# A change to a kernel

A Trainium2 kernel in Tile for eight cores. Each change is traced through the code before it is run; then its result is given, and at the end why.

## The inputs

From the reference program:

~~~python
D_MODEL = 1024
BATCH = 1
SEQ = 512
DEPTH = 1
CHUNK = 128
RET_HEADS = 4
RET_DK = 128
RET_DV = 256
RET_QK_W = RET_HEADS * RET_DK
RET_V_W = RET_HEADS * RET_DV
SGU_GROUPS = 4
SGU_W = 1024
SGU_GW = SGU_W // SGU_GROUPS
D_FF = 2816
CONV_W = 3
ROPE_BASE = 10000.0
EPS = 1e-6
IN_SPLITS = (RET_QK_W, RET_QK_W, RET_V_W, RET_V_W, SGU_W, SGU_W, D_MODEL, D_MODEL)
IN_W = sum(IN_SPLITS)
kernel_name = "hybrid_retention_sgu_convffn_block"
_drawn_inputs = setup_float32
def setup_float32(seed: int = 0) -> dict:
    key = jax.random.key(0)
    ks = jax.random.split(key, 20)
    f32 = jnp.float32
    nrm = lambda k, shape, s: jax.random.normal(k, shape, f32) * s
    gamma0 = 1.0 - 2.0 ** (-5.0 - np.arange(RET_HEADS, dtype=np.float32))
    logit0 = jnp.asarray(np.log(gamma0) - np.log1p(-gamma0), f32)
    return {
        "x": nrm(ks[0], (BATCH, SEQ, D_MODEL), 1.0),
        "g_pre_mix": 1.0 + nrm(ks[1], (D_MODEL,), 0.05),
        "w_in": nrm(ks[2], (D_MODEL, IN_W), D_MODEL ** -0.5),
        "ret_decay_logit": logit0[None, :] + nrm(ks[3], (2, RET_HEADS), 0.1),
        "sgu_ln_g": 1.0 + nrm(ks[4], (SGU_W,), 0.05),
        "sgu_ln_b": nrm(ks[5], (SGU_W,), 0.02),
        "w_spatial": nrm(ks[6], (SGU_GROUPS, CHUNK, CHUNK), CHUNK ** -0.5),
        "b_spatial": nrm(ks[7], (SGU_GROUPS, CHUNK), 0.02),
        "w_ret_o": nrm(ks[8], (RET_V_W, D_MODEL), RET_V_W ** -0.5),
        "w_sgu_o": nrm(ks[9], (SGU_W, D_MODEL), SGU_W ** -0.5),
        "w_out": nrm(ks[10], (D_MODEL, D_MODEL), D_MODEL ** -0.5),
        "g_post_mix": 1.0 + nrm(ks[11], (D_MODEL,), 0.05),
        "g_pre_ffn": 1.0 + nrm(ks[12], (D_MODEL,), 0.05),
        "w_up": nrm(ks[13], (D_MODEL, 2 * D_FF), D_MODEL ** -0.5),
        "conv_w": nrm(ks[14], (CONV_W, 2 * D_FF), CONV_W ** -0.5),
        "conv_b": nrm(ks[15], (2 * D_FF,), 0.02),
        "w_down": nrm(ks[16], (D_FF, D_MODEL), D_FF ** -0.5),
        "g_post_ffn": 1.0 + nrm(ks[17], (D_MODEL,), 0.05),
    }
def setup_float32(seed=0):
    import zlib
    import numpy as np
    out = dict(_drawn_inputs(seed))
    spreads = {}
    factors = {'sgu_ln_b': 4.193, 'b_spatial': 4.633, 'conv_b': 3.396}
    for name, (base, spread) in spreads.items():
        noise = np.random.default_rng([zlib.crc32(name.encode()), seed]).standard_normal(out[name].shape)
        drawn = base * np.exp(spread * noise) if base else spread * noise
        out[name] = __import__('jax').numpy.asarray(drawn.astype(out[name].dtype))
    for name, factor in factors.items():
        out[name] = (out[name] * factor).astype(out[name].dtype)
    return out
def setup_inputs():
    return {k: jnp.asarray(v).astype(jnp.bfloat16) for k, v in setup_float32(0).items()}
~~~

## The kernel

This version passes the check below.

~~~python
import math
import numpy as np
import ml_dtypes
import concourse.bass as bass
import concourse.tile as tile
from concourse import mybir
BF = mybir.dt.bfloat16
F32 = mybir.dt.float32
AF = mybir.ActivationFunctionType
OP = mybir.AluOpType
P = 128
S = 512
D = 1024
NCORE = 8
T = S // NCORE
FF = 2816
FFC = FF // NCORE
EPS = 1e-6
ALL8 = ("core_a", "core_b", "hbm")
PAIR = ("core_a", "core_b")
def input_shard_spec():
    return {
        "x": (None, ALL8, None),
        "ret_decay_logit": (None, PAIR),
        "sgu_ln_g": (ALL8,),
        "sgu_ln_b": (ALL8,),
        "w_spatial": (PAIR, None, None),
        "b_spatial": (PAIR, None),
    }
def _rope_tables():
    half = 64
    inv = (1.0 / (10000.0 ** (np.arange(half, dtype=np.float32) / half))).astype(np.float32)
    ang = np.arange(S, dtype=np.float32)[None, :] * inv[:, None]
    cos, sin = np.cos(ang), np.sin(ang)
    c = np.concatenate([cos, cos], 0)
    s = np.concatenate([sin, -sin], 0)
    return np.concatenate([c, s], 1).astype(ml_dtypes.bfloat16)
def kernel(tc: tile.TileContext, ins: dict, outs: list) -> None:
    nc = tc.nc
    out = outs[0]
    x = ins["x"]
    w_in = ins["w_in"]
    V, A, G, PE = nc.vector, nc.scalar, nc.gpsimd, nc.tensor
    ident_d = nc.inline_tensor(np.eye(P, dtype=ml_dtypes.bfloat16), name="ident_const")
    rope_d = nc.inline_tensor(_rope_tables(), name="rope_const")
    pid = nc.partition_id(engines=[mybir.EngineType.SP, mybir.EngineType.Activation])
    head = pid // 2
    with (
        tc.tile_pool(name="w", bufs=1) as wp,
        tc.tile_pool(name="wk", bufs=2) as wk,
        tc.tile_pool(name="ps", bufs=6, space=bass.MemoryType.PSUM) as pp,
        tc.tile_pool(name="pst", bufs=2, space=bass.MemoryType.PSUM) as pt,
    ):
        def after(load, dep):
            tc.add_manual_dep(load.ins, dep.ins.name, mybir.DependencyInfo(mybir.DependencyClass.Sync, mybir.DependencyReason.DATA), reason="load pacing")
        def psum(name):
            return pp.tile([P, 512], F32, name=name, tag="ps")
        KT = [(0, 128), (128, 128), (256, 96)]
        HALF = 4 * T
        def pair(name, shape_src, shape_dst, dt=BF):
            return wp.tile(shape_src, dt, name=name + "_src"), wp.tile(shape_dst, dt, name=name + "_dst")
        eh = [pair(f"eh{i}", [P, HALF], [P, 8, HALF]) for i in range(2)]
        e0 = pair("e0", [P, 8], [P, 8, 8], F32)
        e1a = pair("e1a", [P, 8, T], [P, 8, T])
        e1b = pair("e1b", [P, 8, 2 * T], [P, 8, 2 * T])
        e1g = pair("e1g", [P, 8, 2 * T], [P, 8, 2 * T])
        e3 = [pair(f"e3{i}", [P, HALF], [P, 8, HALF]) for i in range(2)]
        e4 = [pair(f"e4{i}", [n, 8, T], [n, 8, T]) for i, (o, n) in enumerate(KT)]
        e5 = [pair(f"e5{i}", [P, 256], [P, 8, 256]) for i in range(2)]
        every = [*eh, e0, e1a, e1b, e1g, *e3, *e4, *e5]
        ENG = mybir.EngineType
        with tc.collective(
            replica_groups=[list(range(8))],
            shared_outs=[d[:] for _, d in every],
            sems=len(every),
        ) as cc, tc.manual_schedule(engines={ENG.Activation, ENG.SP, ENG.DVE, ENG.PE, ENG.Pool}):
            slot = {id(p[1]): i for i, p in enumerate(every)}
            GATHER, SCATTER = dict(repeat="R p c -> S p R c"), dict(rearrange="R p S c -> S p R c")
            def exchange(p, how):
                sem = cc.sems[slot[id(p[1])]]
                inc = cc.remote_dma_broadcast_einops(p[1][:], p[0][:], remote_sem=sem, **how)
                trig = cc.last_trigger
                cc.wait_inc(sem, inc, acquire=[p[1][:]])
                return trig
            ones = wp.tile([P, P], BF, name="ones")
            V.memset(ones[:], 1.0)
            warm = wp.tile([P, S], BF, name="warm")
            V.memset(warm[:], 0.0)
            eps_t = wp.tile([P, 1], F32, name="eps_t")
            V.memset(eps_t[:], EPS)
            one_t = wp.tile([P, 1], F32, name="one_t")
            V.memset(one_t[:], 1.0)
            on256 = wp.tile([P, P], BF, name="on256")
            V.memset(on256[:], 1.0 / 256)
            mh = wp.tile([P, 4], F32, name="mh")
            V.memset(mh[:], -0.5)
            identf = wp.tile([P, P], F32, name="identf")
            def warm_pe(n):
                pw = psum("pw")
                for _ in range(n):
                    PE.matmul(pw[:], ones[:], warm[:], start=True, stop=True)
            lgt = wp.tile([P, 2], BF, name="lgt")
            ident = wp.tile([P, P], BF, name="ident")
            rows = wp.tile([8, P], BF, name="rows")
            rows2 = wp.tile([24, P], BF, name="rows2")
            rope = wp.tile([P, 2 * S], BF, name="rope")
            wsp = wp.tile([P, P], BF, name="wsp")
            lnrow = wp.tile([2, P], BF, name="lnrow")
            bsp = wp.tile([P, P], BF, name="bsp")
            xown = wp.tile([T, D], BF, name="xown")
            cvrow = wp.tile([4, 2, FFC], BF, name="cvrow")
            dif = wp.tile([P, 896], F32, name="dif")
            A.preload_act_table_set("natural_log_exp_and_others")
            nc.sync.dma_start(xown[:], x[0, :, :])
            wbig = {n: wk.tile([P, 8, D], BF, name=n + "_sb", tag="W", bufs=4) for n in ("w_sgu_o", "w_ret_o", "w_out")}
            wv = {n: ins[n].rearrange("(k p) n -> p k n", p=P) for n in wbig}
            nc.sync.dma_start(rows[:], ins["g_pre_mix"][:].rearrange("(k p) -> k p", p=P))
            nc.sync.dma_start(wbig["w_sgu_o"][:, 0:2, :], wv["w_sgu_o"][:, 0:2, :])
            nc.scalar.dma_start(ident[:], ident_d[:, :])
            nc.scalar.dma_start(lgt[:], ins["ret_decay_logit"].rearrange("t o -> (t o)").partition_broadcast(P))
            G.iota(dif[:], [[1, 896]], base=-384, channel_multiplier=-1, allow_small_or_imprecise_dtypes=True)
            for i, n in enumerate(("g_post_mix", "g_pre_ffn", "g_post_ffn")):
                G.dma_start(rows2[i * 8:(i + 1) * 8, :], ins[n][:].rearrange("(k p) -> k p", p=P))
            loads = []
            def load(o, i, ahead=3, gate=None):
                d = nc.sync.dma_start(o, i)
                if gate is not None:
                    after(d, gate)
                if len(loads) >= ahead:
                    after(d, loads[-ahead])
                loads.append(d)
                return d
            win_v = w_in.rearrange("(k p) n -> p k n", p=P)
            offs = [4096 + pid * P, 1024 + pid * P, 512 + head * P, head * P, 3072 + pid * P, 2048 + pid * P]
            wt = wp.tile([P, 8, 2 * P], BF, name="wt_svv")
            wb = [wp.tile([P, 8, P], BF, name=f"wb{b}") for b in range(2, 6)]
            for b in range(2):
                load(wt[:, :, b * P:(b + 1) * P], win_v[:, :, bass.ds(offs[b], P)], 4)
            def rstd(o, i, scale):
                A.activation(o, i, AF.Ln, bias=eps_t[:], scale=scale)
                A.activation(o, o, AF.Exp, scale=-0.5)
            warm_pe(5)
            gcol = wp.tile([P, 4, 8], F32, name="gcol")
            ssx = wp.tile([T, 2], F32, name="ssx")
            rsx = wp.tile([T, 1], F32, name="rsx")
            sqa = wk.tile([T, D], BF, name="sq", tag="big", bufs=6)
            px = pt.tile([P, 8, T], BF, name="px", tag="pt")
            for k in range(8):
                PE.transpose(px[:, k, :], xown[:, k * P:(k + 1) * P], ident[0:T, 0:T])
            pv = pt.tile([P, 8], BF, name="pv", tag="pt")
            PE.transpose(pv[:], rows[:], ident[0:8, 0:8])
            A.activation(sqa[:, 0:512], xown[:, 0:512], AF.Square, accum_out=ssx[:, 0:1])
            V.tensor_tensor_reduce(sqa[:, 512:D], xown[:, 512:D], xown[:, 512:D], 1.0, 0.0, OP.mult, OP.add, accum_out=ssx[:, 1:2])
            V.tensor_tensor(ssx[:, 0:1], ssx[:, 0:1], ssx[:, 1:2], OP.add)
            A.activation(rsx[:], ssx[:, 0:1], AF.Ln, bias=eps_t[0:T, :], scale=1.0 / D)
            A.activation(rsx[:], rsx[:], AF.Exp, scale=-0.5)
            dec = wp.tile([P, 896], F32, name="dec")
            lz = wp.tile([P, 2], F32, name="lz")
            la = wp.tile([P, 2], F32, name="la")
            lg = wp.tile([P, 2], F32, name="lg")
            nlgb = wp.tile([P, 1], F32, name="nlgb")
            dmid = wp.tile([P, 2, P], F32, name="dmid")
            V.tensor_scalar(lz[:], lgt[:], 0.0, None, OP.min)
            V.scalar_tensor_tensor(la[:], lz[:], 2.0, lgt[:], OP.mult, OP.subtract)
            xs = wk.tile([T, D], BF, name="xs", tag="big", bufs=6)
            V.tensor_scalar(xs[:], xown[:], rsx[:, 0:1], None, OP.mult)
            V.tensor_copy(gcol[:, 0, :], pv[:])
            A.activation(la[:], la[:], AF.Exp)
            A.activation(la[:], la[:], AF.Ln, bias=one_t[:], scale=1.0)
            ph = [pp.tile([P, 4, T], BF, name=f"ph{h}", tag="ps") for h in range(2)]
            for k in range(8):
                PE.transpose(ph[k // 4][:, k % 4, :], xs[:, k * P:(k + 1) * P], ident[0:T, 0:T])
            teh = []
            for h in range(2):
                ks = slice(4 * h, 4 * h + 4)
                V.tensor_tensor(eh[h][0][:].rearrange("p (k t) -> p k t", k=4), ph[h][:], gcol[:, 0, ks].unsqueeze(2).broadcast_to([P, 4, T]), OP.mult)
                teh.append(exchange(eh[h], GATHER))
            G.dma_start(wsp[:], ins["w_spatial"][0, :, :])
            G.dma_start(lnrow[0:1, :], ins["sgu_ln_g"][:].unsqueeze(0))
            G.dma_start(lnrow[1:2, :], ins["sgu_ln_b"][:].unsqueeze(0))
            G.dma_start(bsp[:], ins["b_spatial"][0, :].partition_broadcast(P))
            load(wb[0][:], win_v[:, :, bass.ds(offs[2], P)], 4, gate=teh[0])
            load(wb[1][:], win_v[:, :, bass.ds(offs[3], P)], 4)
            nc.sync.dma_start(rope[:], rope_d[:, :])
            for b in range(4, 6):
                load(wb[b - 2][:], win_v[:, :, bass.ds(offs[b], P)])
            wg = wp.tile([P, 8, 2 * P], BF, name="wgate")
            load(wg[:], win_v[:, :, bass.ds(5120 + pid * 256, 256)])
            for k in range(2, 8):
                load(wbig["w_sgu_o"][:, k, :], wv["w_sgu_o"][:, k, :], 4)
            nc.sync.dma_start(cvrow[0:3, :, :], ins["conv_w"].rearrange("t (h n) -> t h n", h=2)[:, :, bass.ds(pid * FFC, FFC)])
            nc.sync.dma_start(cvrow[3:4, :, :], ins["conv_b"][:].unsqueeze(0).rearrange("t (h n) -> t h n", h=2)[:, :, bass.ds(pid * FFC, FFC)])
            for k in range(8):
                load(wbig["w_ret_o"][:, k, :], wv["w_ret_o"][:, k, :], 4)
            for hh in range(4):
                load(wbig["w_out"][:, :, hh * 256:(hh + 1) * 256], wv["w_out"][:, :, hh * 256:(hh + 1) * 256])
            wup = []
            wup_v = ins["w_up"].rearrange("(k p) (h n) -> h p k n", p=P, h=2)
            for hh in range(2):
                t = wp.tile([P, 8, FFC], BF, name=f"wup{hh}")
                load(t[:], wup_v[hh][:, :, bass.ds(pid * FFC, FFC)])
                wup.append(t)
            pv = pt.tile([P, 24], BF, name="pv6", tag="pt")
            PE.transpose(pv[:], rows2[:], ident[0:24, 0:24])
            warm_pe(5)
            V.tensor_tensor(lg[:], lz[:], la[:], OP.subtract)
            V.tensor_scalar(nlgb[:], lg[:, 1:2], -1.0, None, OP.mult)
            mid = slice(384, 512)
            V.tensor_scalar(dmid[:, 0, :], dif[:, mid], 0.0, nlgb[:, 0:1], OP.min, OP.mult)
            V.tensor_scalar(dmid[:, 1, :], dif[:, mid], 0.0, lg[:, 0:1], OP.max, OP.mult)
            V.tensor_tensor(dmid[:, 0, :], dmid[:, 0, :], dmid[:, 1, :], OP.add)
            A.activation(dec[:, 0:384], dif[:, 0:384], AF.Exp, scale=nlgb[:])
            A.activation(dec[:, 512:896], dif[:, 512:896], AF.Exp, scale=lg[:, 0:1])
            A.activation(dec[:, mid], dmid[:, 0, :], AF.Exp)
            A.preload_act_table_set("gelu_apprx_tanh_and_others")
            V.tensor_copy(gcol[:, 1:4, :], pv[:].rearrange("p (a k) -> p a k", a=3))
            xoT = wp.tile([P, 8, T], F32, name="xoT")
            hv = [eh[h][1][:].rearrange("p r (k t) -> p k r t", k=4) for h in range(2)]
            hT = wk.tile([P, 8, D], BF, name="hT", tag="W", bufs=4)
            for k in range(8):
                V.tensor_copy(hT[:, k, 0:S].rearrange("p (r t) -> p r t", r=8), hv[k // 4][:, k % 4, :, :])
            def proj(w, o=0):
                ps = psum("pj")
                for k in range(8):
                    PE.matmul(ps[:], w[:, k, o:o + P], hv[k // 4][:, k % 4, :, :], start=(k == 0), stop=(k == 7))
                return ps
            gsv = wp.tile([P, 4, P], F32, name="gsv")
            vt = wp.tile([P, 4, P], BF, name="vt")
            pas = [psum(f"pa{i}") for i in range(4)]
            for h in range(2):
                for i in range(4):
                    for k in range(4):
                        PE.matmul(pas[i][:, 0:256], hT[:, 4 * h + k, i * P:(i + 1) * P], wt[:, 4 * h + k, :], start=(h == 0 and k == 0), stop=(h == 1 and k == 3))
            V.tensor_copy(xoT[:], px[:])
            V.tensor_copy(identf[:], ident[:])
            lncol = wp.tile([P, 2], F32, name="lncol")
            wspT = wp.tile([P, P], BF, name="wspT")
            bmap = wp.tile([P, P], F32, name="bmap")
            pv = pt.tile([P, P], BF, name="pv4", tag="pt")
            PE.transpose(pv[:], wsp[:], ident[:])
            V.tensor_copy(wspT[:], pv[:])
            pv = pt.tile([P, 2], BF, name="pv2", tag="pt")
            PE.transpose(pv[:], lnrow[:], ident[0:2, 0:2])
            V.tensor_copy(lncol[:], pv[:])
            bt = lambda ap: ap.unsqueeze(1).broadcast_to([P, 8, T])
            gb = lambda i, n=T: gcol[:, i, :].unsqueeze(2).broadcast_to([P, 8, n])
            sqx = wp.tile([P, 8, T], BF, name="sqx")
            sx = wp.tile([P, T], F32, name="sx")
            xg1 = wp.tile([P, 8, T], F32, name="xg1")
            xog2 = wp.tile([P, 8, T], BF, name="xog2")
            g12 = wp.tile([P, 8], F32, name="g12")
            g11 = wp.tile([P, 8], F32, name="g11")
            g1m = wp.tile([P, 8, P], BF, name="g1m")
            G.tensor_tensor(g12[:], gcol[:, 1, :], gcol[:, 2, :], OP.mult)
            G.tensor_tensor(g11[:], gcol[:, 1, :], gcol[:, 1, :], OP.mult)
            G.tensor_tensor(sqx[:], xoT[:], xoT[:], OP.mult)
            G.tensor_tensor(xg1[:], xoT[:], gb(1), OP.mult)
            G.tensor_tensor(xog2[:], xoT[:], gb(2), OP.mult)
            def colsum(sq, w=None):
                pss = psum("cs")
                for k in range(8):
                    PE.matmul(pss[:, 0:T], ones[:] if w is None else w[:, k, :], sq[:, k, :], start=(k == 0), stop=(k == 7))
                return pss
            for i in range(4):
                A.activation(gsv[:, i, :], pas[i][:, 0:P], AF.Gelu_apprx_tanh, accum_out=e0[0][:, 2 * i:2 * i + 1])
            for i in range(4):
                sq2 = wk.tile([P, P], F32, name="sq2", tag="sq2")
                V.tensor_tensor_reduce(sq2[:], gsv[:, i, :], gsv[:, i, :], 1.0, 0.0, OP.mult, OP.add, accum_out=e0[0][:, 2 * i + 1:2 * i + 2])
            exchange(e0, GATHER)
            for i in range(4):
                V.tensor_copy(vt[:, i, :], pas[i][:, P:256])
            def rotary(ps, name):
                raw = wk.tile([P, S], BF, name="rraw", tag="half", bufs=6)
                A.activation(raw[:], ps[:], AF.Copy)
                tmp = wk.tile([P, S], BF, name="rtmp", tag="half", bufs=6)
                r = wp.tile([P, S], BF, name=name)
                V.tensor_tensor(tmp[0:64, :], raw[64:128, :], rope[64:128, S:], OP.mult)
                V.tensor_tensor(tmp[64:128, :], raw[0:64, :], rope[0:64, S:], OP.mult)
                t2 = wk.tile([P, S], BF, name="rt2", tag="half", bufs=6)
                V.tensor_tensor(t2[:], raw[:], rope[:, 0:S], OP.mult)
                V.tensor_tensor(r[:], t2[:], tmp[:], OP.add)
                return r
            pk = proj(wb[0])
            prw = psum("prw")
            PE.matmul(prw[:, 0:P], ones[:], wspT[:], start=True, stop=True)
            kT = rotary(pk, "kT")
            V.tensor_copy(g1m[:], g11[:].unsqueeze(2).broadcast_to([P, 8, P]))
            V.scalar_tensor_tensor(bmap[:], prw[:, 0:P], lncol[:, 1:2], bsp[:], OP.mult, OP.add)
            qT = rotary(proj(wb[1]), "qT")
            pu = proj(wb[2])
            uT = wp.tile([P, S], F32, name="uT")
            A.activation(uT[:], pu[:], AF.Gelu_apprx_tanh)
            pT = wp.tile([P, 4, S], BF, name="pT")
            svn = wp.tile([P, 4, P], BF, name="svn")
            b3 = e1b[0][:].rearrange("p s (a t) -> p s a t", a=2)
            bg = e1g[0][:].rearrange("p s (a t) -> p s a t", a=2)
            st = lambda ap: ap.rearrange("p (s t) -> p s t", s=8)
            def gate(f):
                pg = proj(wg, f * P)
                th = wk.tile([P, S], BF, name="thg", tag="half", bufs=6)
                A.activation(th[:], pg[:], AF.Tanh, scale=0.5)
                return th
            scores = []
            for j in range(4):
                ps = psum("psc")
                PE.matmul(ps[:], kT[:, j * P:(j + 1) * P], qT[:], start=True, stop=True)
                scores.append(ps)
            def decayed(j):
                V.scalar_tensor_tensor(pT[:, j, :], scores[j][:], 128.0 ** -0.5, dec[:, 384 - P * j:896 - P * j], OP.mult, OP.mult)
            decayed(0)
            decayed(1)
            ssum = wp.tile([P, 8], F32, name="ssum")
            V.tensor_reduce(ssum[:], e0[1][:].rearrange("p r c -> p c r"), mybir.AxisListType.X, OP.add)
            V.tensor_scalar(ssum[:], ssum[:], 1.0 / D, None, OP.mult)
            sv3 = ssum[:].rearrange("p (i c) -> p i c", c=2)
            var = wp.tile([P, 4], F32, name="var")
            V.tensor_tensor(var[:], sv3[:, :, 0], sv3[:, :, 0], OP.mult)
            V.tensor_tensor(var[:], sv3[:, :, 1], var[:], OP.subtract)
            V.tensor_scalar(var[:], var[:], 0.0, EPS, OP.max, OP.add)
            rsv = wp.tile([P, 4], F32, name="rsv")
            G.tensor_tensor(rsv[:], var[:], mh[:], OP.pow)
            decayed(2)
            decayed(3)
            pg = proj(wb[3])
            th = wk.tile([P, S], F32, name="th", tag="big", bufs=6)
            A.activation(th[:], pg[:], AF.Tanh, scale=0.5)
            V.scalar_tensor_tensor(b3[:, :, 1, :], st(th[:]), 1.0, st(pg[:]), OP.add, OP.mult)
            po = psum("po")
            for j in range(4):
                PE.matmul(po[:], vt[:, j, :], pT[:, j, :], start=(j == 0), stop=(j == 3))
            A.activation(b3[:, :, 0, :], st(po[:]), AF.Copy)
            exchange(e1b, SCATTER)
            for i in range(4):
                V.tensor_scalar(svn[:, i, :], gsv[:, i, :], ssum[:, 2 * i:2 * i + 1], rsv[:, i:i + 1], OP.subtract, OP.mult)
            thg = gate(0)
            pm = psum("pm")
            for i in range(4):
                PE.matmul(pm[:, i * P:(i + 1) * P], svn[:, i, :], wspT[:], start=True, stop=True)
            mx = wk.tile([P, 4, P], F32, name="mx", tag="big", bufs=6)
            V.scalar_tensor_tensor(mx[:], pm[:].rearrange("p (n c) -> p n c", n=4), lncol[:, 0:1], bmap[:].unsqueeze(1).broadcast_to([P, 4, P]), OP.mult, OP.add)
            V.tensor_tensor(e1a[0][:], st(mx[:].rearrange("p n c -> p (n c)")), st(uT[:]), OP.mult)
            exchange(e1a, SCATTER)
            V.tensor_scalar(bg[:, :, 0, :], st(thg[:]), 0.5, 0.5, OP.mult, OP.add)
            thg = gate(1)
            a3 = e1b[1][:].rearrange("p r (a t) -> p r a t", a=2)
            osq = wk.tile([P, 8, T], BF, name="osq", tag="half", bufs=6)
            V.tensor_tensor(osq[:], a3[:, :, 0, :], a3[:, :, 0, :], OP.mult)
            V.tensor_scalar(bg[:, :, 1, :], st(thg[:]), 0.5, 0.5, OP.mult, OP.add)
            exchange(e1g, SCATTER)
            psx = colsum(sqx)
            V.tensor_copy(sx[:], psx[:, 0:T])
            gates = e1g[1][:].rearrange("p r (a t) -> p (r a) t", a=2)
            def fmm(ps, w, rhs_of, fs):
                for i, f in enumerate(fs):
                    for k in range(8):
                        PE.matmul(ps[:, i * T:(i + 1) * T], w[:, k, f * P:(f + 1) * P], rhs_of(k), start=(k == 0), stop=(k == 7))
            k3 = lambda ap: ap.rearrange("p (k t) -> p k t", t=T)
            hs = [slice(0, 4), slice(4, 8)]
            o4 = a3.rearrange("p (h j) a t -> p j h a t", j=2)
            q4 = osq[:].rearrange("p (h j) t -> p j h t", j=2)
            ps1, ps2 = psum("ps1"), psum("ps2")
            for j in range(2):
                PE.matmul(ps1[:, 0:256], on256[:], o4[:, j, :, 0, :], start=(j == 0), stop=(j == 1))
            for j in range(2):
                PE.matmul(ps2[:, 0:256], on256[:], q4[:, j, :, :], start=(j == 0), stop=(j == 1))
            ys = psum("ys")
            fmm(ys, wbig["w_sgu_o"], lambda k: e1a[1][:, k, :], range(8))
            musq = wk.tile([P, 256], F32, name="musq", tag="half", bufs=6)
            A.activation(musq[:], ps1[:, 0:256], AF.Square)
            A.preload_act_table_set("natural_log_exp_and_others")
            va = wk.tile([P, 256], F32, name="va", tag="half", bufs=6)
            hb = lambda ap: ap.rearrange("p (h t) -> p h t", t=T).unsqueeze(2).broadcast_to([P, ap.shape[-1] // T, 2, T])
            h4 = lambda ap: ap.rearrange("p (h j) t -> p h j t", j=2)
            zc = wk.tile([P, 8, T], BF, name="zc", tag="half", bufs=6)
            o5 = a3.rearrange("p (h j) a t -> p h j a t", j=2)
            V.scalar_tensor_tensor(va[:], musq[:], -1.0, ps2[:, 0:256], OP.mult, OP.add)
            V.tensor_scalar(va[:], va[:], 0.0, EPS, OP.max, OP.add)
            A.activation(va[:], va[:], AF.Ln)
            A.activation(va[:], va[:], AF.Exp, scale=-0.5)
            V.tensor_tensor(h4(zc[:]), o5[:, :, :, 0, :], hb(ps1[:, 0:256]), OP.subtract)
            V.scalar_tensor_tensor(zc[:], zc[:], 0.5, a3[:, :, 1, :], OP.mult, OP.mult)
            zr = wk.tile([P, 8, T], BF, name="zr", tag="half", bufs=6)
            for i in range(2):
                V.tensor_tensor(h4(zr[:, hs[i], :]), h4(zc[:, hs[i], :]), hb(va[:, i * 128:(i + 1) * 128]), OP.mult)
            def fmm2(pss, w, rhs):
                for kh in range(2):
                    for f in range(8):
                        for k in range(4 * kh, 4 * kh + 4):
                            PE.matmul(pss[f // 4][:, (f % 4) * T:(f % 4 + 1) * T], w[:, k, f * P:(f + 1) * P], rhs[:, k, :], start=(kh == 0 and k == 0 and f % 4 == 0), stop=(kh == 1 and k == 7 and f % 4 == 3))
            ms = wk.tile([P, 8, T], F32, name="ms", tag="ms", bufs=1)
            V.tensor_tensor(ms[:], k3(ys[:]), gates[:, 8:16, :], OP.mult)
            yr = [psum("yra"), psum("yrb")]
            fmm2(yr, wbig["w_ret_o"], zr)
            cvcol = wp.tile([P, 2, 3, 4], F32, name="cvcol")
            pv = pt.tile([P, 2, 3, 4], BF, name="pv3", tag="pt")
            for hh in range(2):
                for m, (o, n) in enumerate(KT):
                    PE.transpose(pv[0:n, hh, m, :], cvrow[:, hh, o:o + n], ident[0:4, 0:4])
            mr = wk.tile([P, 8, T], F32, name="mr", tag="big", bufs=6)
            mg = wk.tile([P, 8, T], BF, name="mg", tag="half", bufs=6)
            for i in range(2):
                V.tensor_tensor(mr[:, hs[i], :], k3(yr[i][:, 0:256]), gates[:, hs[i], :], OP.mult)
                V.tensor_tensor(mg[:, hs[i], :], mr[:, hs[i], :], ms[:, hs[i], :], OP.add)
            to = [psum("toa"), psum("tob")]
            fmm2(to, wbig["w_out"], mg)
            b4 = lambda ap: ap.unsqueeze(1).broadcast_to([P, 4, T])
            gs = lambda ap: ap.unsqueeze(2).broadcast_to([P, 4, T])
            sqt = wk.tile([P, 8, T], BF, name="sqt", tag="half", bufs=6)
            xtg = wk.tile([P, 8, T], BF, name="xtg", tag="half", bufs=6)
            tgg = wk.tile([P, 8, T], BF, name="tgg", tag="half", bufs=6)
            for i in range(2):
                A.activation(sqt[:, hs[i], :], k3(to[i][:, 0:256]), AF.Square)
                V.tensor_tensor(xtg[:, hs[i], :], k3(to[i][:, 0:256]), xg1[:, hs[i], :], OP.mult)
            s1 = colsum(sqt)
            s3 = colsum(sqt, g1m)
            s2 = colsum(xtg)
            warm_pe(16)
            r1 = wk.tile([P, T], F32, name="r1", tag="rr", bufs=4)
            r1b = wk.tile([P, T], BF, name="r1b", tag="rrb")
            rstd(r1[:], s1[:, 0:T], 1.0 / D)
            A.activation(r1b[:], r1[:], AF.Copy)
            for i in range(2):
                V.tensor_tensor(tgg[:, hs[i], :], k3(to[i][:, 0:256]), gs(g12[:, hs[i]]), OP.mult)
            q1 = wk.tile([P, T], F32, name="q1", tag="rr", bufs=4)
            V.tensor_tensor(q1[:], r1[:], s3[:, 0:T], OP.mult)
            V.scalar_tensor_tensor(q1[:], s2[:, 0:T], 2.0, q1[:], OP.mult, OP.add)
            V.tensor_tensor(q1[:], r1[:], q1[:], OP.mult)
            V.tensor_tensor(q1[:], q1[:], sx[:], OP.add)
            r2 = wk.tile([P, T], F32, name="r2", tag="rr", bufs=4)
            rstd(r2[:], q1[:], 1.0 / D)
            A.preload_act_table_set("gelu_apprx_tanh_and_others")
            V.tensor_tensor(tgg[:], tgg[:], bt(r1b[:]), OP.mult)
            V.tensor_tensor(tgg[:], tgg[:], xog2[:], OP.add)
            te3 = []
            for i in range(2):
                V.tensor_tensor(e3[i][0][:].rearrange("p (k t) -> p k t", k=4), tgg[:, hs[i], :], b4(r2[:]), OP.mult)
                te3.append(exchange(e3[i], GATHER))
            x2 = wk.tile([P, 2, 2, 2, T], F32, name="x2", tag="big", bufs=6)
            ibm = lambda i: x2[:, i].rearrange("p m b t -> p b m t")
            mb_ = lambda ap: ap.rearrange("p (b m) t -> p b m t", b=2)
            for i in range(2):
                V.tensor_tensor(ibm(i), mb_(k3(to[i][:, 0:256])), mb_(gs(gcol[:, 1, hs[i]])), OP.mult)
            V.tensor_tensor(x2[:].rearrange("p i m b t -> p (i m b) t"), x2[:].rearrange("p i m b t -> p (i m b) t"), bt(r1[:]), OP.mult)
            for i in range(2):
                V.tensor_tensor(ibm(i), ibm(i), mb_(xoT[:, hs[i], :]), OP.add)
            px2 = psum("px2")
            for i in range(2):
                for m in range(2):
                    PE.transpose(px2[:, (2 * i + m) * P:(2 * i + m + 1) * P], x2[:, i, m, :, :].rearrange("p b t -> p (b t)"), identf[:])
            x2T = wp.tile([P, 2, 2, P], F32, name="x2T")
            V.tensor_copy(x2T[:].rearrange("p i m f -> p (i m f)"), px2[:])
            V.tensor_copy(cvcol[:, :, 0:2, :], pv[:, :, 0:2, :])
            V.tensor_copy(cvcol[0:96, :, 2, :], pv[0:96, :, 2, :])
            wdn_v = ins["w_down"].rearrange("(r q) n -> q r n", r=8)
            wdn = []
            for m, (o, n) in enumerate(KT):
                t = wk.tile([P, 8, D], BF, name=f"wdn{m}", tag="W", bufs=4)
                if m < 2:
                    for r in range(8):
                        load(t[0:n, r, :], wdn_v[o:o + n, r, :], ahead=4, gate=te3[0] if m == 0 and 2 <= r < 5 else None)
                else:
                    for c in range(4):
                        load(t[0:n, :, c * 256:(c + 1) * 256], wdn_v[o:o + n, :, c * 256:(c + 1) * 256], ahead=4)
                wdn.append(t)
            h2 = [e3[i][1][:].rearrange("p r (k t) -> p k r t", k=4) for i in range(2)]
            for m, (o, n) in enumerate(KT):
                ps2 = [psum("pup") for _ in range(2)]
                order = [(hh, kh) for kh in range(2) for hh in range(2)] if m == 0 else [(hh, kh) for hh in range(2) for kh in range(2)]
                for hh, kh in order:
                    for k in range(4):
                        PE.matmul(ps2[hh][0:n, :], wup[hh][:, 4 * kh + k, o:o + n], h2[kh][:, k, :, :], start=(kh == 0 and k == 0), stop=(kh == 1 and k == 3))
                cs = [wk.tile([P, S], F32, name="cvt", tag="big", bufs=6) for _ in range(2)]
                ga = wk.tile([P, S], F32, name="ga", tag="big", bufs=6)
                cw = lambda hh, j: cvcol[0:n, hh, m, j:j + 1]
                for hh in range(2):
                    A.activation(cs[hh][0:n, :], ps2[hh][0:n, :], AF.Identity, bias=cw(hh, 3), scale=cw(hh, 1))
                for hh in range(2):
                    c, ps = cs[hh], ps2[hh]
                    V.scalar_tensor_tensor(c[0:n, 1:S], ps[0:n, 0:S - 1], cw(hh, 0), c[0:n, 1:S], OP.mult, OP.add)
                    V.scalar_tensor_tensor(c[0:n, 0:S - 1], ps[0:n, 1:S], cw(hh, 2), c[0:n, 0:S - 1], OP.mult, OP.add)
                A.activation(ga[0:n, :], cs[0][0:n, :], AF.Gelu_apprx_tanh)
                c = cs[1]
                V.tensor_tensor(e4[m][0][:], st(ga[0:n, :]), st(c[0:n, :]), OP.mult)
                exchange(e4[m], SCATTER)
            A.preload_act_table_set("natural_log_exp_and_others")
            pd = [psum("pda"), psum("pdb")]
            for m, (o, n) in enumerate(KT):
                for f in range(8):
                    for r in range(8):
                        PE.matmul(pd[f // 4][:, (f % 4) * T:(f % 4 + 1) * T], wdn[m][0:n, r, f * P:(f + 1) * P], e4[m][1][:, r, :], start=(m == 0 and r == 0 and f % 4 == 0), stop=(m == 2 and r == 7 and f % 4 == 3))
            sqc = wk.tile([P, 8, T], BF, name="sqc", tag="half", bufs=6)
            tg2 = [wk.tile([P, 2, 2, T], BF, name=f"tg2{i}", tag="tg2") for i in range(2)]
            ptg = [pt.tile([P, 2, P], BF, name=f"ptg{i}", tag="pt") for i in range(2)]
            mb = lambda ap: ap.rearrange("p (b m) t -> p b m t", b=2)
            bm = lambda t: t[:].rearrange("p m b t -> p b m t")
            for i in range(2):
                A.activation(sqc[:, hs[i], :], k3(pd[i][:, 0:256]), AF.Square)
                V.tensor_tensor(bm(tg2[i]), mb(k3(pd[i][:, 0:256])), mb(gs(gcol[:, 3, hs[i]])), OP.mult)
            s4 = psum("s4")
            for b in range(2):
                for k in range(8):
                    PE.matmul(s4[b * T:(b + 1) * T, 0:1], sqc[:, k, :], ones[:, 0:1], start=(k == 0), stop=(k == 7))
            for i in range(2):
                for m in range(2):
                    PE.transpose(ptg[i][:, m, :], tg2[i][:, m, :, :].rearrange("p b t -> p (b t)"), ident[:])
            r3 = wk.tile([P, 1], F32, name="r3", tag="r3")
            rstd(r3[:], s4[:, 0:1], 1.0 / D)
            ov = out[0, :, :].rearrange("(r t) (i b n) -> i b t r n", r=8, i=2, b=2)
            for i in range(2):
                V.scalar_tensor_tensor(e5[i][0][:], ptg[i][:].rearrange("p m f -> p (m f)"), r3[:, 0:1], x2T[:, i, :, :].rearrange("p m f -> p (m f)"), OP.mult, OP.add)
                exchange(e5[i], GATHER)
            for i in range(2):
                nc.sync.dma_start(ov[i, 0], e5[i][1][0:64, :, :])
                nc.scalar.dma_start(ov[i, 1], e5[i][1][64:128, :, :])
~~~

## The check

Each version is built for the chip and then run in the instruction-level simulator with its race detector on. The run must end, and the outputs must be finite and agree with the reference within bounds. A version can fail by a data race, a semaphore race, a deadlock, NaN or inf, wrong values, a read of memory that it has not written, or a refusal by the build. The simulator fills memory that was never written with NaN and refuses most reads of bytes that still belong to an earlier tile. Tile gives a tile its slot at its first write; tiles of one tag take their slots in the order in which the code first writes them, while other ready work may be reordered; a deadlock over slots is found when the kernel is built.

## Change 1, to the kernel above

~~~diff
--- before.py
+++ after.py
@@ -115,7 +115,7 @@
             wbig = {n: wk.tile([P, 8, D], BF, name=n + "_sb", tag="W", bufs=4) for n in ("w_sgu_o", "w_ret_o", "w_out")}
             wv = {n: ins[n].rearrange("(k p) n -> p k n", p=P) for n in wbig}
             nc.sync.dma_start(rows[:], ins["g_pre_mix"][:].rearrange("(k p) -> k p", p=P))
-            nc.sync.dma_start(wbig["w_sgu_o"][:, 0:2, :], wv["w_sgu_o"][:, 0:2, :])
+            nc.sync.dma_start(wbig["w_sgu_o"][:, 0:1, :], wv["w_sgu_o"][:, 0:1, :])
             nc.scalar.dma_start(ident[:], ident_d[:, :])
             nc.scalar.dma_start(lgt[:], ins["ret_decay_logit"].rearrange("t o -> (t o)").partition_broadcast(P))
             G.iota(dif[:], [[1, 896]], base=-384, channel_multiplier=-1, allow_small_or_imprecise_dtypes=True)
@@ -186,14 +186,14 @@
                 load(wb[b - 2][:], win_v[:, :, bass.ds(offs[b], P)])
             wg = wp.tile([P, 8, 2 * P], BF, name="wgate")
             load(wg[:], win_v[:, :, bass.ds(5120 + pid * 256, 256)])
-            for k in range(2, 8):
+            for k in range(1, 8):
                 load(wbig["w_sgu_o"][:, k, :], wv["w_sgu_o"][:, k, :], 4)
             nc.sync.dma_start(cvrow[0:3, :, :], ins["conv_w"].rearrange("t (h n) -> t h n", h=2)[:, :, bass.ds(pid * FFC, FFC)])
             nc.sync.dma_start(cvrow[3:4, :, :], ins["conv_b"][:].unsqueeze(0).rearrange("t (h n) -> t h n", h=2)[:, :, bass.ds(pid * FFC, FFC)])
             for k in range(8):
                 load(wbig["w_ret_o"][:, k, :], wv["w_ret_o"][:, k, :], 4)
-            for hh in range(4):
-                load(wbig["w_out"][:, :, hh * 256:(hh + 1) * 256], wv["w_out"][:, :, hh * 256:(hh + 1) * 256])
+            for k in range(8):
+                load(wbig["w_out"][:, k, :], wv["w_out"][:, k, :], 4)
             wup = []
             wup_v = ins["w_up"].rearrange("(k p) (h n) -> h p k n", p=P, h=2)
             for hh in range(2):
@@ -202,7 +202,7 @@
                 wup.append(t)
             pv = pt.tile([P, 24], BF, name="pv6", tag="pt")
             PE.transpose(pv[:], rows2[:], ident[0:24, 0:24])
-            warm_pe(5)
+            warm_pe(7)
             V.tensor_tensor(lg[:], lz[:], la[:], OP.subtract)
             V.tensor_scalar(nlgb[:], lg[:, 1:2], -1.0, None, OP.mult)
             mid = slice(384, 512)
@@ -382,15 +382,15 @@
             zr = wk.tile([P, 8, T], BF, name="zr", tag="half", bufs=6)
             for i in range(2):
                 V.tensor_tensor(h4(zr[:, hs[i], :]), h4(zc[:, hs[i], :]), hb(va[:, i * 128:(i + 1) * 128]), OP.mult)
-            def fmm2(pss, w, rhs):
-                for kh in range(2):
+            def fmm2(pss, w, rhs, cuts):
+                for lo, hi in zip(cuts, cuts[1:]):
                     for f in range(8):
-                        for k in range(4 * kh, 4 * kh + 4):
-                            PE.matmul(pss[f // 4][:, (f % 4) * T:(f % 4 + 1) * T], w[:, k, f * P:(f + 1) * P], rhs[:, k, :], start=(kh == 0 and k == 0 and f % 4 == 0), stop=(kh == 1 and k == 7 and f % 4 == 3))
+                        for k in range(lo, hi):
+                            PE.matmul(pss[f // 4][:, (f % 4) * T:(f % 4 + 1) * T], w[:, k, f * P:(f + 1) * P], rhs[:, k, :], start=(k == 0 and f % 4 == 0), stop=(k == 7 and f % 4 == 3))
             ms = wk.tile([P, 8, T], F32, name="ms", tag="ms", bufs=1)
             V.tensor_tensor(ms[:], k3(ys[:]), gates[:, 8:16, :], OP.mult)
             yr = [psum("yra"), psum("yrb")]
-            fmm2(yr, wbig["w_ret_o"], zr)
+            fmm2(yr, wbig["w_ret_o"], zr, (0, 4, 8))
             cvcol = wp.tile([P, 2, 3, 4], F32, name="cvcol")
             pv = pt.tile([P, 2, 3, 4], BF, name="pv3", tag="pt")
             for hh in range(2):
@@ -402,7 +402,7 @@
                 V.tensor_tensor(mr[:, hs[i], :], k3(yr[i][:, 0:256]), gates[:, hs[i], :], OP.mult)
                 V.tensor_tensor(mg[:, hs[i], :], mr[:, hs[i], :], ms[:, hs[i], :], OP.add)
             to = [psum("toa"), psum("tob")]
-            fmm2(to, wbig["w_out"], mg)
+            fmm2(to, wbig["w_out"], mg, (0, 4, 6, 7, 8))
             b4 = lambda ap: ap.unsqueeze(1).broadcast_to([P, 4, T])
             gs = lambda ap: ap.unsqueeze(2).broadcast_to([P, 4, T])
             sqt = wk.tile([P, 8, T], BF, name="sqt", tag="half", bufs=6)
@@ -443,12 +443,6 @@
             V.tensor_tensor(x2[:].rearrange("p i m b t -> p (i m b) t"), x2[:].rearrange("p i m b t -> p (i m b) t"), bt(r1[:]), OP.mult)
             for i in range(2):
                 V.tensor_tensor(ibm(i), ibm(i), mb_(xoT[:, hs[i], :]), OP.add)
-            px2 = psum("px2")
-            for i in range(2):
-                for m in range(2):
-                    PE.transpose(px2[:, (2 * i + m) * P:(2 * i + m + 1) * P], x2[:, i, m, :, :].rearrange("p b t -> p (b t)"), identf[:])
-            x2T = wp.tile([P, 2, 2, P], F32, name="x2T")
-            V.tensor_copy(x2T[:].rearrange("p i m f -> p (i m f)"), px2[:])
             V.tensor_copy(cvcol[:, :, 0:2, :], pv[:, :, 0:2, :])
             V.tensor_copy(cvcol[0:96, :, 2, :], pv[0:96, :, 2, :])
             wdn_v = ins["w_down"].rearrange("(r q) n -> q r n", r=8)
@@ -469,6 +463,13 @@
                 for hh, kh in order:
                     for k in range(4):
                         PE.matmul(ps2[hh][0:n, :], wup[hh][:, 4 * kh + k, o:o + n], h2[kh][:, k, :, :], start=(kh == 0 and k == 0), stop=(kh == 1 and k == 3))
+                if m == 0:
+                    px2 = psum("px2")
+                    for i in range(2):
+                        for mm in range(2):
+                            PE.transpose(px2[:, (2 * i + mm) * P:(2 * i + mm + 1) * P], x2[:, i, mm, :, :].rearrange("p b t -> p (b t)"), identf[:])
+                    x2T = wp.tile([P, 2, 2, P], F32, name="x2T")
+                    V.tensor_copy(x2T[:].rearrange("p i m f -> p (i m f)"), px2[:])
                 cs = [wk.tile([P, S], F32, name="cvt", tag="big", bufs=6) for _ in range(2)]
                 ga = wk.tile([P, S], F32, name="ga", tag="big", bufs=6)
                 cw = lambda hh, j: cvcol[0:n, hh, m, j:j + 1]
~~~

### Trace

1. The diff, hunk by hunk.
   - The first `w_sgu_o` load shrinks from planes 0:2 to 0:1 (SBUF, tag "W").
   - The later `w_sgu_o` loop starts at k=1.
   - `w_out` is loaded as 8 k-planes with `ahead` 4, instead of 4 column quarters with `ahead` 3. The `loads` list grows.
   - `warm_pe(5)` becomes `warm_pe(7)` (one "ps" tile).
   - `fmm2` takes `cuts`. Its start/stop flags lose the `kh` terms. Calls use (0,4,8) for `yr` and (0,4,6,7,8) for `to` (two PSUM banks each).
   - The `px2` transposes and the `x2T` copy move from before the `w_down` loads into the m=0 trip of the up-projection, after its matmuls. This touches tags "ps" and "big" and the PE and DVE streams.

2. Does every plane of `w_sgu_o` still get written? The first load covers `[:, 0:1, :]`, plane 0. The loop `for k in range(1, 8)` covers 1, 2, ..., 7. The union is 0..7, each once, on the same source planes of `wv`. Reads come in `fmm(ys, wbig["w_sgu_o"], ...)` for k=0..7. No unwritten byte remains.

3. Does `w_out` get fully written? `load(wbig["w_out"][:, k, :], wv["w_out"][:, k, :], 4)` for k=0..7 writes [128, 1024] per trip, and eight trips fill [128, 8, 1024]. The form is that of the `w_ret_o` loads, and both sides have shape [128, 1024] bf16. A row per partition is 2 KiB contiguous, so descriptors are few: the 65,535-per-engine limit in the Trainium skill's DMA page is far off.

4. Can the pacing edges make a cycle? `after(d, loads[-ahead])` takes an element appended earlier, so every edge points back in the sync stream.
   - `w_out` k=0 waits on `w_ret_o` k=4; k=7 waits on `w_out` k=3.
   - `wup0`, with ahead 3, waits on `w_out` k=5; `wup1` waits on `w_out` k=6.
   - `wdn0` r=0, ahead 4, waits on the fourth last: `w_out` k=6, since the list ends `w_out` 6, 7, `wup0`, `wup1`.

   The `teh[0]` and `te3[0]` gates also lie earlier in the code and are unchanged. No forward edge appears.

5. Tag "W", bufs 4: the order of first writes remains `w_sgu_o`, `w_ret_o`, `w_out`, `hT`, `wdn0`, `wdn1`, `wdn2`. Four fit at once. `wdn0` needs a slot whose readers are done; the `w_sgu_o` readers are the `ys` matmuls, which wait on nothing from `w_down`. Closed by that order.

6. `warm_pe(7)` loops over `PE.matmul(pw[:], ones[:], warm[:], start=True, stop=True)`. It writes one bank seven times, all by TensorE, from operands memset at the start. The number of "ps" tiles is unchanged, so later slot positions do not shift.

7. Accumulation bits of `fmm2(to, ..., (0, 4, 6, 7, 8))`. The Trainium skill's PSUM page states that a starting matmul clears the bits of its whole bank over the written quadrants, and that a non-starting matmul overwrites where the bit is clear and adds where it is set.
   - First trip, (lo,hi)=(0,4): f=0, k=0 starts bank `toa` and writes columns 0:64. k=1..3 add there. f=1, k=0 has start False; columns 64:128 have clear bits, so it overwrites. f=2 and f=3 likewise. f=4, k=0 starts `tob`.
   - Middle trip (4,6): k=4,5 never satisfy `k == 0`; all bits are set, so all add.
   - Trip (6,7): k=6 adds.
   - Last trip (7,8): k=7 for f=0..7; stop is True at f=3 and f=7, the last matmul in each bank.

   Each output column block receives k=0..7 exactly once, and only one clear happens per bank. For (0,4,8) the condition `k == 0` implies the old `kh == 0`, and `k == 7` implies `kh == 1`, so the flags match the earlier ones.

8. Do the right-hand operands exist for each segment? `mg` halves: `hs[0]` covers k 0..3 and `hs[1]` covers 4..7. Segment (0,4) reads the first half; the others read the second. Both halves are written earlier in code by DVE, and Tile emits the waits from tile accesses.

9. The moved block: names. Inside `if m == 0` the inner index is `mm`, so `m`, which `cw` and `e4[m]` use, is left at 0. `x2T` is first used at the `e5` step, after the loop; the m=0 trip always binds it. `identf` was written near `xoT`, long before. The transpose is fp32 to fp32, [128,128] into 512-byte column blocks: (2i+mm)*128 gives 0, 128, 256, 384, filling 512 fp32, exactly one bank.

10. Is `x2` still held when the transposes read it? The "big" first-write order from the start is `sq`, `xs`, `th`, `mx`, `mr`, `x2`, then `cvt`, `cvt`, `ga` of m=0. With six slots, `x2` is the sixth; the m=0 tiles reuse those of `sq`, `xs` and `th`, and m=1 takes `mx`, `mr` and then `x2` for `ga`. The `x2` readers are the m=0 transposes, which precede m=1's `ga` in code and in the PE stream. The release is ordered after them.

11. PSUM "ps" slots, six. Before the loop come `toa`, `tob`, `s1`, `s3`, `s2`, `pw`. Earlier `px2` was seventh; now the two m=0 `pup` tiles are seventh and eighth and `px2` ninth. The two `pup` tiles and `px2` need three of these six slots, so three of the earlier tiles must be released first. Could PE wait for `toa` while DVE waits for PE? The last readers of `toa`/`tob` are the `ibm(i)` multiplies on DVE, which depend on `to` and `gcol` only. They stand before any `pup` reader, so DVE reaches them. m=1 and m=2 need two slots each; those of m=0's `pup` tiles are released by m=0's conv steps. `pda` and `pdb` then need two more; that of `px2` is freed by the `x2T` copy. Every release lies earlier in each stream.

12. Is there a new cross-engine or cross-core cycle? PE: m=0 matmuls wait on `e3` arrivals, then transposes wait on the `x2` adds (DVE). DVE: the `x2` adds and `cvcol` copies come first, then `x2T` waits for the transposes, then the conv steps. Peers' `e3` sends come from `exchange(e3[i], GATHER)`, which precedes all of this on every core, so no core's send waits on its own `x2T`. The chain runs one way.

13. Bank sharing: `px2` has its own bank. DVE reads it in the `x2T` copy after the transposes; ACT meanwhile reads `ps2` in other banks. `pv`, still `pv3` in pool "pst", is copied before the loop as earlier, and `ptg` comes later.

14. Forecast: the riskiest new access is the moved transposes' late read of `x2` and their later `px2` slot. It is closed by the "big" order, with `x2` reused only by m=1's `ga`, and by the `ibm` multiplies preceding every `pup` reader on DVE. The segmented accumulation keeps one start per bank through `k == 0 and f % 4 == 0`. No fault was met, so a pass is expected.

Verdict before the run: it passes the check (chance of passing: 93 in 100).

### Result

The version passed the check.

## Why change 1 passed

A near version read memory that it had not written, or went out of bounds:

~~~text
concourse.bass_interp.WorkerFailure: Worker process crashed during simulation: 1 (exit code 1), 2 (exit code 1), 3 (exit code 1), 4 (exit code 1), 5 (exit code 1), 6 (exit code 1), 7 (exit code 1), 8 (exit code 1)
Worker 1 raised RuntimeError: Attempt to read data for sbuf tensor e40_dst_127 (id: 22) accessed memory that's uninitialized
(The other workers' errors are in this exception's `raised`, and on stderr.)
~~~

From that version to this one:

~~~diff
--- before.py
+++ after.py
@@ -467,6 +467,6 @@
                     px2 = psum("px2")
                     for i in range(2):
-                        for m in range(2):
-                            PE.transpose(px2[:, (2 * i + m) * P:(2 * i + m + 1) * P], x2[:, i, m, :, :].rearrange("p b t -> p (b t)"), identf[:])
+                        for mm in range(2):
+                            PE.transpose(px2[:, (2 * i + mm) * P:(2 * i + mm + 1) * P], x2[:, i, mm, :, :].rearrange("p b t -> p (b t)"), identf[:])
                     x2T = wp.tile([P, 2, 2, P], F32, name="x2T")
                     V.tensor_copy(x2T[:].rearrange("p i m f -> p (i m f)"), px2[:])
~~~

The place where this change could most easily break is the moved `px2` block. It now sits inside `for m, (o, n) in enumerate(KT)`, and the rest of that trip still uses `m`: `cw` reads `cvcol[0:n, hh, m, j:j + 1]`, and `e4[m]` is written and exchanged. A Python `for` rebinds its index in the enclosing function, and the lambda `cw` looks `m` up when called. This rule comes from the language, read in the printed code.

The line that keeps it right is `for mm in range(2):`, so `m` is still 0 after the transposes and the first trip sends `e4[0]`.

In the near version `for m in range(2):` leaves `m` at 1. The first trip then writes `e4[1][0]` and calls `exchange(e4[1], SCATTER)`, the second does so again, and the third sends `e4[2]`. Nothing ever sends or announces a count for `e4[0]`, so its destination stays unwritten and its readers have nothing to wait for. That fits the message, which names `e40_dst_127`; the reader is likely the first `pd` matmul with `e4[0][1][:, 0, :]`. The first trip would also take the convolution columns of m=1, a wrong value behind the reported read. Before the move the block stood outside the loop, where `for m` harmed nothing, since the next loops rebind `m`.

On a chip. No chip run of this version is shown, and a pass in the simulator leaves that open.

The trace in hindsight. The forecast was right. Step 9 decided it: the inner index is `mm`, so `m`, "which `cw` and `e4[m]` use, is left at 0". The near run shows what the other name costs.

Step 12 is false in "no core's send waits on its own `x2T`". That holds for the `e3` sends and the earlier ones, not for the later ones: each `e5` source is computed from `x2T[:, i, :, :]`, and the `e4` sources follow the `x2T` copy on DVE. The order still runs one way.

Step 10 is loose in placing m=1's `ga` "in the PE stream": `ga` is written by `A.activation`, on ScalarE, and it is the release of `x2` after its last transpose that orders that write. The slot list of step 10 and the pacing edges of step 4 recount correctly. The pass settles, for the simulator, the doubts over "ps" and "big" slot reuse and over the segmented accumulation. The closing step named `x2` lifetime as the riskiest access rather than the index.

To carry over. When a block with its own `for` is moved into another loop, check that its index does not rebind a name that later lines of the same trip, or lambdas called there, still use.
